# A change to a kernel

A Trainium2 kernel in raw Bass. Each change is traced through the code before it is run; then its result is given, and at the end why.

## The inputs

From the reference program:

~~~python
D_MODEL = 1024
BATCH = 1
SEQ = 1024
DEPTH = 1
N_META = 16
D_MIX = D_MODEL
LRU_WIDTH = D_MIX // 2
LRU_HEADS = 8
LRU_HEAD_DIM = LRU_WIDTH // LRU_HEADS
LRU_CONV = 4
LRU_C = 8.0
MLA_HEADS = 8
QK_NOPE = 64
QK_ROPE = 32
QK_DIM = QK_NOPE + QK_ROPE
V_DIM = (D_MIX - LRU_WIDTH) // MLA_HEADS
Q_LORA = 256
KV_LORA = 128
ROPE_THETA = 10000.0
Q_BLOCK = 128
D_FF = 2816
FFN_CONV = 3
EPS = 1e-6
NEG_INF = -1e30
IN_COLS = 2 * LRU_WIDTH + Q_LORA + KV_LORA + QK_ROPE
kernel_name = "hymba_rglru_mla_convglu_encoder"
_drawn_inputs = setup_inputs
def setup_inputs(seed: int = 0) -> dict:
    key = jax.random.key(seed)
    ks = jax.random.split(key, 32)
    f32 = jnp.float32
    def nrm(k, shape, fan_in):
        return jax.random.normal(k, shape, f32) * (fan_in ** -0.5)
    def gain(k, shape):
        return 1.0 + 0.02 * jax.random.normal(k, shape, f32)
    L = DEPTH
    a0 = jax.random.uniform(ks[10], (L, 2, LRU_WIDTH), f32, 0.9, 0.999)
    return {
        "x": jax.random.normal(ks[0], (BATCH, SEQ, D_MODEL), f32),
        "meta_tokens": jax.random.normal(ks[1], (N_META, D_MODEL), f32),
        "norm_mix_g": gain(ks[2], (L, D_MODEL)),
        "w_in": nrm(ks[3], (L, D_MODEL, IN_COLS), D_MODEL),
        "conv_lru_w": nrm(ks[4], (L, LRU_CONV, LRU_WIDTH), LRU_CONV),
        "conv_lru_b": 0.01 * jax.random.normal(ks[5], (L, LRU_WIDTH), f32),
        "lru_w_a": nrm(ks[6], (L, 2, LRU_HEADS, LRU_HEAD_DIM, LRU_HEAD_DIM), LRU_HEAD_DIM),
        "lru_b_a": 0.1 * jax.random.normal(ks[7], (L, 2, LRU_WIDTH), f32),
        "lru_w_x": nrm(ks[8], (L, 2, LRU_HEADS, LRU_HEAD_DIM, LRU_HEAD_DIM), LRU_HEAD_DIM),
        "lru_b_x": 0.1 * jax.random.normal(ks[9], (L, 2, LRU_WIDTH), f32),
        "lru_lambda": jnp.log(a0) - jnp.log1p(-a0),
        "lru_gate_g": gain(ks[11], (L, LRU_WIDTH)),
        "q_latent_g": gain(ks[12], (L, Q_LORA)),
        "w_uq": nrm(ks[13], (L, Q_LORA, MLA_HEADS * QK_DIM), Q_LORA),
        "kv_latent_g": gain(ks[14], (L, KV_LORA)),
        "w_ukv": nrm(ks[15], (L, KV_LORA, MLA_HEADS * (QK_NOPE + V_DIM)), KV_LORA),
        "q_norm_g": gain(ks[16], (L, QK_DIM)),
        "k_norm_g": gain(ks[17], (L, QK_DIM)),
        "mla_out_g": gain(ks[18], (L, MLA_HEADS * V_DIM)),
        "w_out": nrm(ks[19], (L, D_MIX, D_MODEL), D_MIX),
        "norm_ffn_g": gain(ks[20], (L, D_MODEL)),
        "w_ffn_up": nrm(ks[21], (L, D_MODEL, 2 * D_FF), D_MODEL),
        "conv_ffn_w": nrm(ks[22], (L, FFN_CONV, D_FF), FFN_CONV),
        "conv_ffn_b": 0.01 * jax.random.normal(ks[23], (L, D_FF), f32),
        "w_ffn_down": nrm(ks[24], (L, D_FF, D_MODEL), D_FF),
    }
def setup_inputs(seed=0):
    import zlib
    import numpy as np
    out = dict(_drawn_inputs(seed))
    spreads = {}
    factors = {'lru_b_a': 4.846,
     'lru_b_x': 3.138,
     'lru_gate_g': 5.191,
     'q_latent_g': 5.53,
     'kv_latent_g': 3.043,
     'q_norm_g': 5.045,
     'k_norm_g': 5.48,
     'mla_out_g': 5.512,
     'norm_ffn_g': 5.176,
     'conv_ffn_b': 8.0}
    for name, (base, spread) in spreads.items():
        noise = np.random.default_rng([zlib.crc32(name.encode()), seed]).standard_normal(out[name].shape)
        drawn = base * np.exp(spread * noise) if base else spread * noise
        out[name] = __import__('jax').numpy.asarray(drawn.astype(out[name].dtype))
    for name, factor in factors.items():
        out[name] = (out[name] * factor).astype(out[name].dtype)
    return out
~~~

## The kernel

This version passes the check below. Parts that the changes do not touch are left out, as marked.

~~~python
from contextlib import ExitStack
import numpy as np
import concourse.bass as bass
from concourse import mybir
F32 = mybir.dt.float32
F32R = mybir.dt.float32r
ACT = mybir.ActivationFunctionType
ALU = mybir.AluOpType
AX = mybir.AxisListType
P = 128
D = 1024
KD = D // P
META = 16
SEQ = 1024
T = META + SEQ
XT = SEQ // P
NT = XT + 1
LRU = 512
LF = LRU // P
# ... lines 20 to 22 left out
NOPE, ROPE = 64, 32
# ... lines 24 to 27 left out
NFF = FF // P
# ... lines 29 to 62 left out
def split_products(nc, out, w_h, w_l, x_h, x_l, first, last):
    nc.tensor.matmul(out, w_h, x_h, start=first, stop=False)
    nc.tensor.matmul(out, w_h, x_l, start=False, stop=False)
    return nc.tensor.matmul(out, w_l, x_h, start=False, stop=last)
M_SMALL = 0
M_YL = 1400
M_A = M_YL + LF * T
# ... lines 70 to 93 left out
M_LRU = M_XC1 + T
# ... lines 95 to 102 left out
def front_phase(nc, place, con, yl, qk, v, bank, dram, sem):
# ... lines 104 to 113 left out
    A, X, W = ([place(f"lru_{name}{d}", M_LRU + T * (3 * d + i), (T,)) for d in range(2)]
# ... lines 115 to 144 left out
    half = ROPE // 2
# ... lines 146 to 150 left out
        return LOAD_CH if (kind, f) in (("x", 0), ("c", 0)) else CH
# ... lines 152 to 175 left out
    def wait_read(eng, u):
        if u in act_reads:
            eng.wait_ge(sem["read_act"], act_reads.index(u) + 1)
        else:
            eng.wait_ge(sem["read_dve"], dve_reads.index(u) + 1)
    def last_user(b, n):
        return next((units[m] for m in range(n - 1, -1, -1) if bank_no[m] == b), None)
    LOADS = [(META, 0)] + [(P, META + P * i) for i in range(XT)]
# ... lines 184 to 205 left out
    with nc.Block() as block:
        @block.sync
        def _(sp):
            def load_x(j):
                if j == 0:
                    sp.dma_start(x_meta[0:META], dram["meta_tm"]).then_inc(sem["x_meta_in"], 16)
# ... lines 212 to 214 left out
                sp.dma_start(x_sb[(j - 1) % 4], dram["x_tm"][P * j - P:P * j, :]).then_inc(sem["xt_in"][(j - 1) % 4], 16)
            def load_w(n):
                if n >= 3:
                    wait_tile(sp, tiles[n - 3])
                if tiles[n][0] == "k":
                    sp.dma_start(w_raw[n % 3][:, :, 0:ROPE], dram["w_k"]).then_inc(sem["w_in"][n % 3], 16)
                else:
                    m = n if n < 7 else n - 1
                    sp.dma_start(w_raw[n % 3], dram["w_in"][m]).then_inc(sem["w_in"][n % 3], 16)
            def load_gw(f):
                if f:
                    wait_tile(sp, ("G", f - 1))
                sp.dma_start(gw_raw, dram["gate_w"][f]).then_inc(sem["gw_in"], 16)
            sp.dma_start(par, dram["par"]).then_inc(sem["par_in"], 16)
            sp.dma_start(ident, dram["ident"]).then_inc(sem["ident_in"], 16)
            load_x(0)
            load_x(1)
            sp.dma_start(mix_g, dram["mix_g"].unsqueeze(0).broadcast_to([P, D])).then_inc(sem["mix_g_in"], 16)
# ... lines 233 to 241 left out
            for name in ("gqk", "rope_c", "rope_s"):
                sp.dma_start(con[name], dram[name]).then_inc(sem["con_in"], 16)
# ... lines 244 to 258 left out
            sp.dma_start(uq_raw, dram["w_uq"].rearrange("(k p) n -> p k n", p=P)).then_inc(sem["uq_in"], 16)
            sp.dma_start(ukv_raw, dram["w_ukv"]).then_inc(sem["ukv_in"], 16)
        @block.gpsimd
        def _(pool):
# ... lines 263 to 303 left out
        def _(act):
# ... lines 305 to 312 left out
            def square_x(j):
                n, _ = LOADS[j]
# ... lines 315 to 319 left out
            def std_x(j):
                n, _ = LOADS[j]
# ... lines 322 to 359 left out
            def decay(f, between):
# ... lines 361 to 364 left out
                for d in range(2):
                    nc.scalar.activation(W[d], A[d], ACT.Tanh, bias=p2[d], scale=p2[d]).then_inc(sem["w_tanh"], 1)
# ... lines 367 to 370 left out
                for d in range(2):
                    nc.scalar.activation(A[d], A[d], ACT.Exp, bias=n4[d], scale=n4[d]).then_inc(sem["a_exp"], 1)
# ... lines 373 to 478 left out
        def _(dve):
# ... lines 480 to 488 left out
            def var_x(j):
                n, _ = LOADS[j]
# ... lines 491 to 493 left out
            def scale_x(j):
                n, _ = LOADS[j]
# ... lines 496 to 528 left out
            def low_c(k, c):
                c0, cn = chunk(("c", k, c))
                g = col("q_g", k) if k < 2 else col("kv_g", 0)
                dve.wait_ge(sem["c_hi"], c_units.index(("c", k, c)) + 1)
# ... lines 533 to 556 left out
            def recurrence(f):
# ... lines 558 to 569 left out
                nc.vector.tensor_tensor(yl[:, f, :], yl[:, f, :], W[1], ALU.add).then_inc(sem["lru_sum"], 1)
            def gate_out(f):
                dve.wait_ge(sem["lru_sum"], f + 1)
                wait_read(dve, ("g", f, 2))
                nc.vector.tensor_tensor(yl[:, f, :], yl[:, f, :], gel, ALU.mult).then_inc(sem["y_lru"], 1)
# ... lines 575 to 664 left out
            def sum_q(i):
                st = stat[0:rows(i), i % 2]
                dve.wait_ge(sem["q_squares"], i + 1)
                nc.vector.tensor_reduce(st[:, 16:24], qsq[0:rows(i)], AX.X, ALU.add).then_inc(sem["q_summed"], 1)
            def sum_k(i):
                st = stat[0:rows(i), i % 2]
                dve.wait_ge(sem["k_squares"], i + 1)
                nc.vector.tensor_reduce(st[:, 24:32], ksq[0:rows(i)], AX.X, ALU.add).then_inc(sem["k_summed"], 1)
# ... lines 673 to 710 left out
        def _(pe):
# ... lines 712 to 718 left out
            def transpose_x(j):
                n, _ = LOADS[j]
# ... lines 721 to 740 left out
            def gate_products(f):
                pe.wait_ge(sem["gw_lo"], f + 1)
                pe.wait_ge(sem["xc_lo"], f + 1)
                for u in units_of("G", f):
                    _, _, d, w, c = u
# ... lines 746 to 808 left out
M_YM = M_2
M_ATT = M_YM + (KD // 2) * (SEQ + 2)
SLOTS = NT
STACK = 80
PAIRS = XT // 2
NB = 7
PC = NB * (KD // 2) * P
M_XH = M_YL
M_H = M_XH + PAIRS * PC
M_R1 = M_H + XT * D
M_XL = M_YM + (KD // 2) * (SEQ + 2) - 2 * PC
M_R2 = M_XL + PAIRS * PC
M_WO = M_R1
# ... lines 822 to 829 left out
def attention_out_phase(nc, place, con, qk, v, yl, ym, res_t, x_h, x_l, up_raw, s_h, s_l, halo, bank, dram, sem):
# ... lines 831 to 848 left out
    x_one = place("x_one", M_ATT + 2 * T, (T,))[QK:QK + 2]
    x_all = place("x_all", M_ATT + 4 * T + 2 * T, (T,))[QK:QK + NX]
    x_row = place("x_row", M_ATT + 2 * T, (T,), parts=NX)
    M_Z = at
    assert M_Z % 8 == 0
# ... lines 854 to 857 left out
    def s_ps(g):
        return bank(2 * (g % 2), 2)
    o_ps = bank(4, 2)
# ... lines 861 to 867 left out
    def side_jobs(h, s):
        places = [None] * 4
        for plan, head in [(PREPARE, h + 1), (META_QUERIES, h), (LRU_SUMS, h)]:
            if 0 <= head < HEADS and not (plan is META_QUERIES and h != END) and not (plan is LRU_SUMS and h != END - 2):
                for i, kind in enumerate(plan.get(s, NONE)):
                    if kind:
                        assert places[i] is None
# ... lines 875 to 878 left out
    number = {j: n for n, j in enumerate(jobs)}
# ... lines 880 to 882 left out
    def side_of(j):
        n = number[j]
        return bank([6, 7, 0, 1, 2, 3][n % 6] if n < first else 6 + (n - first) % 2, 1)
# ... lines 886 to 890 left out
    def hi_upto(j):
        return sum(HIGH.get(i[0], 0) for i in jobs[:number[j]])
# ... lines 893 to 895 left out
    gain = {w: con["par"][0:QK, COLS["qk_g"] + i:COLS["qk_g"] + i + 1] for i, w in enumerate("qk")}
# ... lines 897 to 902 left out
    def y_of(h):
        return ym[half_of(h), h // 2, 0:SEQ]
# ... lines 905 to 907 left out
    def recip_row(eng, h):
# ... lines 909 to 911 left out
        eng.dma_start(dram["recip"].rearrange("(a b) -> a b", b=XT), rs).then_inc(sem["recip_row"], 16)
        eng.wait_ge(sem["recip_row"], 16 * (h + 1))
        if h:
            eng.wait_ge(sem["y_mul"], h)
# ... lines 916 to 923 stand in the diff
    raw0 = [place(f"wo_raw0{b}", at + half * b, (half,)) for b in range(3)] + [place("wo_raw07", M_ATT, (half,))]
    at += 3 * half
    y_sq2 = place("y_sq2", M_ATT + 4 * T, (SEQ + 2,))
    yl_h = [place(f"yl_h{b}", at + half * b, (LF, P), F32R) for b in range(2)]; at += 2 * half
    yl_l = [place(f"yl_l{b}", (M_QK, M_WO + KD * half)[b], (LF, P), F32R) for b in range(2)]
# ... lines 929 to 935 stand in the diff
    y_l = [place(f"y_l{b}", at + 2048 * b + 1024, (KD, P), F32R) for b in range(2)]; at += 4096
    hn = [place(f"hn{b}", at + D * b, (D,)) for b in range(2)]; at += 2 * D
    tb = [place(f"tok_sum{b}", at + half * b, (half,)) for b in range(3)]; at += 3 * half
    fg = place("ffn_g", at, (D,)); at += D
# ... lines 940 to 946 stand in the diff
    r_y, ss2, r2 = [stat[:, NT * w:NT * w + NT] for w in range(2)], stat[:, 32:32 + NT], stat[:, 48:48 + NT]
    def out_rows(i):
        return P if i < XT else 2
    def sum_cols(w, i):
        if w:
            return ym_cols(i)
        return slice(2 + P * i, 2 + P * i + P) if i < XT else slice(0, 2)
    def yl_cols(i):
        return slice(META + P * i, META + P * i + P) if i < XT else slice(META - 2, META)
# ... lines 956 to 994 stand in the diff
        return hn[t % 2]
    def hn_source(n):
        p, name = divmod(n, NB)[0], BLOCKS[n % NB]
        a, b = hn
        return {"b11": a[:, 0:half], "b21": a[:, half:], "b22": b[:, half:], "t1": tb[0], "t3": b[:, 0:half],
# ... lines 1000 to 1003 left out
    def block_ps(n):
        return bank(4 + n % 4)
    NBLK = PAIRS * NB
    def blocks_in(t):
        if t < 2:
            return []
        if t > NT - 1:
            return list(range(NBLK - 5, NBLK))
        p, odd = divmod(t - 2, 2)
        if odd:
            return [NB * p + j for j in (2, 3, 4, 5)]
        return ([NB * p - 1] if p else []) + [NB * p, NB * p + 1]
    with nc.Block() as block:
        @block.sync
        def _(sp):
            for h in range(HEADS):
                if h == END:
                    sp.wait_ge(sem["ysum"], 4)
                    for k in range(4):
                        sp.dma_start(raw_of(k), dram["w_out"][P * k:P * k + P, 0:half]).then_inc(sem["wo_a"][k], 16)
# ... lines 1024 to 1028 left out
                if h == END:
                    sp.wait_ge(sem["side_done"], number[("tm", END)] + 1)
                    for i in range(4):
                        sp.dma_start(res_t[:, i, :], dram["x_tm"][P * i:P * i + P, :]).then_inc(sem["res_a"], 16)
                if h:
                    recip_row(sp, h - 1)
            for i in range(4, XT):
                sp.dma_start(res_t[:, i, :], dram["x_tm"][P * i:P * i + P, :]).then_inc(sem["res_b"], 16)
            sp.wait_ge(sem["s_done"], SLOTS * END)
            for k in range(LF, KD):
# ... lines 1039 to 1056 stand in the diff
            def settle(ins):
                sets[0] += 1
                ins.then_inc(sem["b_set"], 1)
# ... lines 1060 to 1068 left out
            for kind, j in ORDER:
                pieces = y_pieces(kind, j)
                for m, (y, high, low_part) in enumerate(pieces):
                    pool.wait_ge(sem["y_hi"], y_count(kind, j) - len(pieces) + m + 1)
                    nc.gpsimd.tensor_tensor(low_part, y, f32(high), ALU.subtract).then_inc(sem["y_lo"], 1)
        @block.scalar
        def _(act):
            def job(j):
# ... lines 1077 to 1106 left out
                      .then_inc(sem["side_read_act"], 1)
                    return
                else:
# ... lines 1110 to 1118 stand in the diff
                k = m % KD
# ... lines 1120 to 1126 stand in the diff
                nc.scalar.activation(sq, y, ACT.Square).then_inc(sem["ysq"], 1)
            def std_y(w):
                act.wait_ge(sem["y_var"], 2 * w + 1)
# ... lines 1130 to 1133 left out
            def out_jobs(h, s):
                if 1 <= h <= LF and s == 0:
                    if h >= 3:
                        act.wait_ge(sem["ysum"], h - 2)
                    square(y_sum if h == 1 else y_sq, yl[:, h - 1, META - 2:])
                if (h, s) == (END - 2, 3):
                    std_y(0)
                if (h, s) == (END - 2, 2):
                    act.wait_ge(sem["side_done"], number[("ys", END - 2)] + 1)
                    act.wait_ge(sem["y_mul"], 4)
                    square(y_sum[:, 0:SEQ], ym[:, 0, 0:SEQ])
                if (h, s) == (END - 2, 4):
                    act.wait_ge(sem["ysum"], 3)
                    square(y_sq[:, 0:SEQ], ym[:, 1, 0:SEQ])
                if h == END - 1 and s >= 5:
                    split_w(s - 5)
                if (h, s) == (END, 1):
                    split_y("L", 0)
                if (h, s) == (END, 2):
                    act.wait_ge(sem["wo_lo"], 4)
                if (h, s) == (END, 3):
                    act.wait_ge(sem["y_mul"], 6)
                    square(y_sq2[:, 0:SEQ], ym[:, 2, 0:SEQ])
                if h == END and s in (2, 4, 5, 7, 8):
                    split_y("L", {2: 1, 4: 2, 5: 3, 7: 4, 8: 5}[s])
# ... lines 1159 to 1192 left out
            for m in range(LF, KD):
                split_w(m)
            split_y("L", 6)
            split_y("L", 7)
# ... lines 1197 to 1219 stand in the diff
                    act.wait_ge(sem["tok_sum"], 4 * p + 4)
                nc.scalar.activation(hn_of(t)[0:n], res(i)[0:n], ACT.Square, accum_out=ss2[0:n, t:t + 1]).then_inc(sem["h_sq"], 1)
            def std_h(t):
                n = out_rows(second[t])
                act.wait_ge(sem["h_var"], t + 1)
                nc.scalar.activation(ss2[0:n, t:t + 1], ss2[0:n, t:t + 1], ACT.Sqrt).then_inc(sem["h_std"], 1)
# ... lines 1226 to 1238 stand in the diff
                square_h(t)
                for n in blocks[1:1 if t == NT - 2 else 3]:
                    high_h(n)
                std_h(t)
                for n in blocks[1 if t == NT - 2 else 3:]:
                    high_h(n)
                if t == 1:
                    act.wait_ge(sem["up_in"][0], 16)
                    nc.scalar.activation(s_h[0], up_raw[:, 0].rearrange("p (k n) -> p k n", k=4), ACT.Copy)\
                      .then_inc(sem["up_hi"], 1)
            act.wait_ge(sem["halo_t"], 1)
            nc.scalar.activation(halo, bank(0)[:, 0:2 * KD].rearrange("p (k n) -> p k n", n=2)[:, :, 1], ACT.Copy)\
              .then_inc(sem["halo_in"], 1)
        @block.vector
        def _(dve):
# ... lines 1254 to 1264 left out
            def split_w(m):
                k = m % KD
                g = par[:, COLS["out_g"] + k:COLS["out_g"] + k + 1]
                dve.wait_ge(sem["wo_hi"], m + 1)
                if m == KD:
                    dve.wait_ge(sem["wo_mm"], XT + 1)
                nc.vector.scalar_tensor_tensor(out=wo(m // KD, k)[1], in0=raw_of(m), scalar=g,
                                               in1=f32(wo(m // KD, k)[0]), op0=ALU.mult, op1=ALU.subtract)\
                  .then_inc(sem["wo_lo"], 1)
            def sum_y(n, squares, sq, k):
                dve.wait_ge(sem["ysq"], squares)
                if n > 1:
                    dve.wait_ge(sem["ysum"], n - 1)
                w = SEQ if n > 3 else SEQ + 2
                nc.vector.tensor_tensor(y_sum[:, 0:w], y_sum[:, 0:w], sq[:, 0:w], ALU.add).then_inc(sem["ysum"], 1)
            def add(u, ps, w, i, c):
                n = out_rows(i)
                cs = slice(half * c, half * c + half)
                nc.vector.scalar_tensor_tensor(out=res(i)[0:n, cs], in0=ps[0:n], scalar=r_y[w][0:n, i:i + 1],
                                               in1=res(i)[0:n, cs], op0=ALU.mult, op1=ALU.add).then_inc(sem["h_done"], 1)
            def add_lru(j):
                dve.wait_ge(sem["wo_mm"], j + 1)
# ... lines 1287 to 1291 left out
            def out_jobs(h, s):
# ... lines 1293 to 1298 left out
                if h == END and s == 0:
                    split_w(0)
                    split_w(1)
                if h == END and s == 1:
                    split_w(2)
                    split_w(3)
                if (h, s) == (END, 4):
                    sum_y(5, 7, y_sq2, 2)
                if (h, s) == (HEADS, 1):
                    split_w(4)
                    split_w(5)
                    add_lru(4)
            def job(j):
# ... lines 1312 to 1329 left out
                elif kind == "am":
                    s3 = side[:, 0:XT * META].rearrange("p (i n) -> p i n", n=META)
                    link(nc.vector.tensor_reduce(mx3[:, 2 * XT:3 * XT], s3, AX.X, ALU.max))
                    wait_read(dve, ("a15", h))
                    ins = nc.vector.tensor_reduce(mx_all, mx3.rearrange("p (c t) -> p t c", c=3), AX.X, ALU.max)
# ... lines 1335 to 1340 left out
                elif kind == "xo":
                    link(nc.vector.tensor_tensor(x_v[0:VD, 1, :], side[0:VD, 0:2 * NX], x_v[0:VD, 0, :], ALU.add))
                    x4 = x_v[0:VD, 1, :].rearrange("p (h w c) -> p h w c", w=2, c=2)
                    for o in range(2):
                        ins = nc.vector.tensor_tensor(ym[VD * o:VD * o + VD, :, SEQ:SEQ + 2], x4[:, o::2, 0],
# ... lines 1346 to 1351 left out
            for h, s in steps:
# ... lines 1353 to 1381 left out
                if h >= 1 and s == (4 if h < HEADS else 2):
                    dve.wait_ge(sem["sums_in"], 16 * h)
                    nc.vector.reciprocal(rs, rs).then_inc(sem["sums_recip"], 1)
                    if h == HEADS:
                        split_w(6)
                        split_w(7)
# ... lines 1388 to 1392 left out
                if h == HEADS - 1 and s == 1:
                    dve.wait_ge(sem["x_in"], 16 * HEADS)
                    x_m = x_v[QK:QK + NX, 3, 0:1]
                    link(nc.vector.tensor_reduce(x_m, x_all, AX.X, ALU.max))
                    nc.vector.tensor_scalar(x_m, x_m, -SCALE, None, ALU.mult).then_inc(sem["x_max"], 1)
                if h == HEADS - 1 and s == 3:
                    dve.wait_ge(sem["x_exp"], 1)
                    link(nc.vector.tensor_reduce(x_v[0:NX, 3, 1:2], x_row, AX.X, ALU.add))
                    link(nc.vector.reciprocal(x_v[0:NX, 3, 2:3], x_v[0:NX, 3, 1:2]))
                    nc.vector.tensor_scalar(x_row, x_row, x_v[0:NX, 3, 2:3], None, ALU.mult).then_inc(sem["x_prob"], 1)
                out_jobs(h, s)
# ... lines 1404 to 1431 stand in the diff
                nc.vector.tensor_scalar(ss2[0:n, t:t + 1], ss2[0:n, t:t + 1], 1.0 / D, EPS, ALU.mult, ALU.add)\
                  .then_inc(sem["h_var"], 1)
            def normalise(t):
                i = second[t]
                n = out_rows(i)
# ... lines 1437 to 1440 left out
            def token_sums(p):
# ... lines 1442 to 1445 left out
                nc.vector.tensor_tensor(tb[0], b[:, 0:half], a[:, 0:half], ALU.subtract).then_inc(sem["tok_sum"], 1)
                dve.wait_ge(sem["tok_sum"], 4 * p + 1)
                nc.vector.tensor_tensor(b[:, 0:half], b[:, half:], b[:, 0:half], ALU.subtract).then_inc(sem["tok_sum"], 1)
                nc.vector.tensor_tensor(tb[1], b[:, half:], tb[0], ALU.subtract).then_inc(sem["tok_sum"], 1)
                dve.wait_ge(sem["tok_sum"], 4 * p + 3)
                nc.vector.tensor_tensor(tb[2], a[:, half:], tb[1], ALU.subtract).then_inc(sem["tok_sum"], 1)
            def low_h(n):
                dve.wait_ge(sem["hn_hi"], n + 1)
# ... lines 1454 to 1465 stand in the diff
                var_h(t)
                for n in blocks[early:3 if early == 2 else 1]:
                    low_h(n)
                normalise(t)
                if t % 2:
                    token_sums(t // 2)
                for n in blocks[3 if early == 2 else 1:]:
                    low_h(n)
                if t == 1:
                    dve.wait_ge(sem["up_hi"], 1)
                    nc.vector.tensor_tensor(s_l[0], up_raw[:, 0].rearrange("p (k n) -> p k n", k=4), f32(s_h[0]),
                                            ALU.subtract).then_inc(sem["up_lo"], 1)
        @block.tensor
        def _(pe):
            def tile_of(i):
                return slice(P * i, P * i + P) if i < XT else slice(SEQ, T)
            def job(j):
# ... lines 1483 to 1506 left out
                elif kind == "ys":
                    pe.wait_ge(sem["ysum"], 3)
                    ins = sums_y(0, side)
# ... lines 1510 to 1530 left out
            def meta_pv(m):
                side = side_of(("xo", HEADS - 1))
                if m == 0:
                    wait_read(pe, ("xt", HEADS - 1))
                    pe.wait_ge(sem["h_done"], 2)
# ... lines 1536 to 1540 left out
            def sums_y(w, ps):
                for j in range(NT):
                    ins = nc.tensor.matmul(ps[0:out_rows(j), 2 * j:2 * j + 2], y_sum[:, sum_cols(w, j)], ones[:, 0:2],
                                           start=True, stop=True)
                return ins
            def lru_products(j, k):
                if k == 0:
                    pe.wait_ge(sem["y_lo"], y_count("L", j))
# ... lines 1549 to 1554 left out
                    else:
                        pe.wait_ge(sem["h_done"], {1: 1, 3: 3, 4: 4, 6: 5, 7: 6}[j])
                if j == 0:
                    pe.wait_ge(sem["wo_lo"], k + 1)
                yh, y_lo = split_of("L", j)
                ins = split_products(nc, lru_bank(j), yh[:, k, :], y_lo[:, k, :], *wo(0, k), k == 0, k == LF - 1)
                if k == LF - 1:
                    ins.then_inc(sem["wo_mm"], 1)
# ... lines 1563 to 1615 left out
                    if 0 <= g - 2 < G:
                        pv(g - 2, c)
                    place_job(h, s, js, 2 + c)
# ... lines 1619 to 1647 stand in the diff
                    pe.wait_ge(sem["hn"], 2 * p + (1 if b < 2 else 2))
                else:
                    pe.wait_ge(sem["tok_sum"], 4 * p + b - 2)
# ... lines 1651 to 1679 stand in the diff
            pe.wait_ge(sem["h_done"], 4 * NT)
            for k in range(KD):
                ins = nc.tensor.transpose(bank(0)[:, 2 * k:2 * k + 2], hn_of(NT - 1)[0:2, P * k:P * k + P], ident[0:2, 0:2])
            ins.then_inc(sem["halo_t"], 1)
def ffn_phase(nc, place, con, h, x_h, x_l, up_raw, s_h, s_l, halo, bank, dram, out, sem):
    at = M_R2 + 3072
# ... lines 1686 to 1702 left out
    assert at <= WORDS and M_R1 + 1544 <= M_XL, at
    up_first = [place(f"up_first{e}", M_R2 + 3072 + 2560 + (2 * D + 2 * SEQ) * e + 2 * D, (SEQ,)) for e in range(2)]
# ... lines 1705 to 1707 left out
    GROUPS = NFF // 2
    NU = 2 * XT
    raw = [up_raw[:, b].rearrange("p (k n) -> p k n", k=4) for b in range(4)]
# ... lines 1711 to 1722 left out
    def acc(j, a):
        b = PRODUCTS[j][2]
        return bank(a if b == 0 else b)
# ... lines 1726 to 1745 left out
    def over_groups(eng, first, steady, last):
        first(0)
        with eng.Fori(1, GROUPS - 1) as g:
            steady(g)
        last(GROUPS - 1)
    with nc.Block() as block:
        @block.sync
        def _(sp):
            def load(n, b):
                sp.dma_start(up_raw[:, b], dram["w_up"][bass.ds(n, 1), b].rearrange("o p n -> p (o n)"))\
                  .then_inc(sem["up_in"][b], 16)
# ... lines 1757 to 1778 left out
            for n in range(NU):
                i, c = TILES[n // 2], n % 2
                sp.wait_ge(sem["dn_read"], reads(GROUPS - 1, n + 1))
# ... lines 1782 to 1785 left out
        def _(pool):
# ... lines 1787 to 1793 left out
        def _(act):
# ... lines 1795 to 1798 left out
            def raw_in(b, g, a):
                act.wait_ge(sem["up_in"][b], 32 * g + 16 * a + 16)
# ... lines 1801 to 1839 left out
            def tap(g, m):
                ready(act, "acc_dve", dve_reads(g, 0, E12))
                if m == 0:
                    ready(act, "a_lo", 4 * g)
                    act.wait_ge(sem["halo_mm"], g + 1)
                    for e in range(2):
                        nc.scalar.activation(gs[e][:, 1:2], bank(1)[:, 2 * e:2 * e + 1], ACT.Copy).then_inc(sem["halo_in"], 1)
# ... lines 1847 to 1905 left out
        def _(dve):
# ... lines 1907 to 1917 left out
            def sum_s1(g, a):
                ready(dve, "pr_mm", products(g, a, P5 - 7))
                for b in (A21, A22):
                    dve.wait_ge(sem["up_in"][b], 32 * g + 16 * a + 16)
# ... lines 1922 to 1949 left out
            def halo_part(g, c):
                if c == 0:
                    if not isinstance(g, int) or g:
                        dve.wait_ge(sem["halo_mm"], g)
                    dve.wait_ge(sem["up_in"][A11], 32 * g + 16)
                    dve.wait_ge(sem["up_in"][A21], 32 * g + 16)
                else:
                    dve.wait_ge(sem["up_in"][A12], 32 * g + 16)
                    dve.wait_ge(sem["up_in"][A22], 32 * g + 16)
                blocks = up_raw.rearrange("p (m c) n -> p m c n", c=2)[:, :, c, :]
# ... lines 1960 to 1992 left out
            def add_down(g, n):
# ... lines 1994 to 1998 left out
                nc.vector.tensor_tensor(r, bank(4 + n % 4), r, ALU.add).then_inc(sem["dn_read"], 1)
# ... lines 2000 to 2081 left out
        def _(pe):
# ... lines 2083 to 2158 left out
def build(nc, dram, out):
    with ExitStack() as ctx:
        place = Place(nc)
        con = constants(place)
        sem = {n: ctx.enter_context(nc.semaphore(n)) for n in SEMS}
        sem["xt_in"] = [ctx.enter_context(nc.semaphore(f"xt_in{b}")) for b in range(4)]
        sem["wo_a"] = [ctx.enter_context(nc.semaphore(f"wo_a{b}")) for b in range(4)]
        sem["wo_in"] = [ctx.enter_context(nc.semaphore(f"wo_in{b}")) for b in range(4)]
        sem["up_in"] = [ctx.enter_context(nc.semaphore(f"up_in{b}")) for b in range(4)]
# ... lines 2168 to 2170 left out
        def bank(b, n=1):
            return all_banks[:, 512 * b:512 * (b + n)]
        yl = place("y_lru", M_YL, (LF, T))
        qk = place("qk", M_QK, (NT, 2 * HEADS * QK))
        v = place("v", M_V, (NT, HEADS * VW), F32R)
        front_phase(nc, place, con, yl, qk, v, bank, dram, sem)
        ym = place("y_mla", M_YM, (KD // 2, SEQ + 2))
        h = place("h", M_H, (XT, D))
        x_h, x_l, up_raw, s_h, s_l = norm_maps(place)
        halo = place("halo", con["late"], (KD,))
        attention_out_phase(nc, place, con, qk, v, yl, ym, h, x_h, x_l, up_raw, s_h, s_l, halo, bank, dram, sem)
        ffn_phase(nc, place, con, h, x_h, x_l, up_raw, s_h, s_l, halo, bank, dram, out, sem)
# ... lines 2183 to 2231 left out
def kernel(**inputs):
# ... lines 2233 to 2235 left out
    arrays, dram = {}, {}
    for name, a in _pack(inputs).items():
        arrays[f"in_{name}"] = a
        dram[name] = nc.dram_tensor(f"in_{name}", a.shape, mybir.dt.from_np(a.dtype), kind="ExternalInput").ap()
    dram["recip"] = nc.dram_tensor("recip", (SEQ,), F32, kind="Internal").ap()
# ... lines 2241 to 2244 left out
~~~

## The check

Each version is built for the chip and then run in the instruction-level simulator with its race detector on. The run must end, and the outputs must be finite and agree with the reference within bounds. A version can fail by a data race, a semaphore race, a deadlock, NaN or inf, wrong values, a read of memory that it has not written, or a refusal by the build. The simulator fills memory that was never written with NaN and refuses most reads of bytes that still belong to an earlier tile.

## Change 1, to the kernel above

~~~diff
--- before.py
+++ after.py
@@ -916,8 +916,12 @@
         eng.dma_start(rb, dram["recip"].unsqueeze(0).broadcast_to([VD, SEQ])).then_inc(sem["recip_in"], 16)
     half = D // 2
     wo_l1 = place("wo_l1", M_WO, (KD, half), F32R)
-    wo_h0 = [place("wo_h0_lru", M_WO, (LF, half), F32R), place("wo_h0_mla", M_A, (LF, half), F32R)]
-    wo_l0 = [place("wo_l0_lru", M_WO + LF * half, (LF, half), F32R), place("wo_l0_mla", M_A + LF * half, (LF, half), F32R)]
+    wo_h0 = [place(f"wo_h0{k}", M_WO + half * k, (half,), F32R) for k in range(LF)] +\
+            [place(f"wo_h0{LF + k}", M_A + half * k, (half,), F32R) for k in range(LF)]
+    wo_l0 = [place(f"wo_l0{k}", M_WO + half * (LF + k), (half,), F32R) for k in range(LF)] +\
+            [place(f"wo_l0{LF}", M_A + half * LF, (half,), F32R)] +\
+            [place(f"wo_l0{LF + k}", M_R2 + half * k, (half,), F32R) for k in range(1, LF)]
+    assert M_A + half * (LF + 1) <= M_XH + 2 * PC
     at = M_Z
     y_sum = place("y_sum", at, (SEQ + 2,)); at += 1032
     y_sq = place("y_sq", at, (SEQ + 2,))
@@ -929,7 +933,7 @@
     raw03 = place("wo_raw03", at - half, (half,))
     y_sqx = place("y_sqx", M_QK + half, (LF, 2))
     assert at <= WORDS and M_WO + (KD + 1) * half <= M_2 and M_QK + half + 8 <= M_H
-    raw1 = [place(f"wo_raw1{b}", M_ATT + (T if b < 2 else 3 * T) + half * (b % 2), (half,)) for b in range(4)]
+    raw1 = [place(f"wo_raw1{b}", M_ATT + (1, 3, 5, 6)[b // 2] * T + half * (b % 2), (half,)) for b in range(KD)]
     at = M_R2 + 3072
     wo_h1 = place("wo_h1", at, (KD, half), F32R); at += KD * half
     y_h = [place(f"y_h{b}", at + 2048 * b, (KD, P), F32R) for b in range(2)]
@@ -940,7 +944,7 @@
     hm = place("h_meta", at, (D,), parts=2); at += D
     assert at <= WORDS
     def wo(c, k):
-        return (wo_h1[:, k, :], wo_l1[:, k, :]) if c else (wo_h0[k // LF][:, k % LF, :], wo_l0[k // LF][:, k % LF, :])
+        return (wo_h1[:, k, :], wo_l1[:, k, :]) if c else (wo_h0[k], wo_l0[k])
     ymeta_h, ymeta_l = (place(f"y_meta_{n}", con["late"] + 304 + 16 * b, (KD, 2), F32R) for b, n in enumerate("hl"))
     par, ones = con["par"], con["ones"]
     stat = con["stat"].rearrange("p a b -> p (a b)")
@@ -956,39 +960,37 @@
     def ym_cols(i):
         return slice(P * i, P * i + P) if i < XT else slice(SEQ, SEQ + 2)
     second = [i for p in range(PAIRS - 1, -1, -1) for i in (p, p + PAIRS)] + [XT]
-    ORDER = [("L", j) for j in range(XT)] + [("X", 0)] + [("M", j) for j in range(XT)] +\
-            [("P", j) for j in range(XT)]
+    ORDER = [("L", j) for j in range(XT)] + [("X", 0)] + [("T", t) for t in range(XT)]
+    GROUPS = [("M", 0), ("M", 1), ("A", 0), ("B", 0), ("A", 1), ("B", 1)]
+    for t in range(2, NT):
+        GROUPS += {6: [("M", 6), ("M", 7), ("M", XT)], 7: [], XT: []}.get(t, [("M", t)]) + [("A", t), ("B", t)]
     def y_count(kind, j):
         n = ORDER.index((kind, j)) + 1
-        return n + len([1 for k, _ in ORDER[:n] if k in "XP"])
-    Y_ALL = y_count("P", XT - 1)
-    FIRST = 2 * XT + 2
+        return n + len([1 for k, _ in ORDER[:n] if k in "XT"])
+    def upto(kind, t):
+        return XT + 1 + GROUPS.index((kind, t)) + 1
+    Y_ALL = y_count("T", XT - 1)
+    ALL = XT + 1 + len(GROUPS)
     def split_of(kind, j):
         if kind == "L":
             return yl_h[j % 2], yl_l[j % 2]
         if kind == "X" or j == XT:
             return ymeta_h, ymeta_l
-        if kind == "M":
-            return y_h[j % 2][:, LF:, :], y_l[j % 2][:, LF:, :]
         return y_h[j % 2], y_l[j % 2]
     def y_pieces(kind, j):
-        i = second[j] if kind == "P" else XT if kind == "X" else j
+        i = {"L": j, "X": XT, "T": second[j]}[kind]
         n = out_rows(i)
         yh, y_lo = split_of(kind, j)
         if kind == "L":
             return [(yl[:, :, yl_cols(i)], yh[:, :, 0:n], y_lo[:, :, 0:n])]
-        if kind == "M":
-            return [(ym[:, :, ym_cols(i)], yh[:, :, 0:n], y_lo[:, :, 0:n])]
-        return [(yl[:, :, yl_cols(i)], yh[:, 0:LF, 0:n], y_lo[:, 0:LF, 0:n]),
-                (ym[:, :, ym_cols(i)], yh[:, LF:, 0:n], y_lo[:, LF:, 0:n])]
+        return [(ym[:, :, ym_cols(i)], yh[:, LF:, 0:n], y_lo[:, LF:, 0:n]),
+                (yl[:, :, yl_cols(i)], yh[:, 0:LF, 0:n], y_lo[:, 0:LF, 0:n])]
     side_x, side_y = side_of(("xt", END)), side_of(("xo", END))
     L_SLOT = {3: 0, 4: 1, 6: 2, 7: 3}
     def lru_bank(j):
         return side_y if j in (0, 1, 5, 7) else side_x
-    def pair_of(u):
-        return 2 * (u % 2)
     def raw_of(m):
-        return raw03 if m == 3 else raw0[m % 4] if m < KD else raw1[m % 4]
+        return raw03 if m == 3 else raw0[m % 4] if m < KD else raw1[m - KD]
     def res(i):
         return res_t[:, i, :] if i < XT else hm
     def hn_of(t):
@@ -1039,18 +1041,20 @@
                 sp.wait_ge(sem["wo_lo"], k - LF + 1)
                 sp.dma_start(raw0[k % 4], dram["w_out"][P * k:P * k + P, 0:half]).then_inc(sem["wo_a"][k % 4], 16)
             sp.wait_ge(sem["s_done"], G)
-            for k in range(4):
+            for k in range(LF):
                 sp.dma_start(raw1[k], dram["w_out"][P * k:P * k + P, half:]).then_inc(sem["wo_in"][k], 16)
             recip_row(sp, END)
             sp.wait_ge(sem["wo_mm"], XT)
             sp.wait_ge(sem["wo_lo"], KD)
+            for k in range(LF, KD):
+                sp.dma_start(raw1[k], dram["w_out"][P * k:P * k + P, half:]).then_inc(sem["wo_a"][k - LF], 16)
             sp.dma_start(hm, dram["meta_tm"][META - 2:META, :]).then_inc(sem["res_in"], 16)
             sp.dma_start(fg, dram["ffn_g"]).then_inc(sem["res_in"], 16)
-            for b in range(4):
+            sp.wait_ge(sem["wo_lo"], 2 * KD)
+            sp.dma_start(up_raw[:, 0, :], dram["w_up"][0, 0]).then_inc(sem["up_in"][0], 16)
+            sp.wait_ge(sem["wo_mm"], upto("M", XT))
+            for b in range(1, 4):
                 sp.dma_start(up_raw[:, b, :], dram["w_up"][0, b]).then_inc(sem["up_in"][b], 16)
-            for k in range(4, KD):
-                sp.wait_ge(sem["wo_lo"], KD + k - 3)
-                sp.dma_start(raw1[k % 4], dram["w_out"][P * k:P * k + P, half:]).then_inc(sem["wo_in"][k % 4], 16)
         @block.gpsimd
         def _(pool):
             sets = [0]
@@ -1110,9 +1114,8 @@
                     return
                 ins.then_inc(sem["side_hi"], 1)
             def split_y(kind, j):
-                before_it = {"L": j - 1, "M": XT + j, "X": 0, "P": 2 * XT + j + (j > 1)}[kind]
-                if j >= 2 or kind == "P":
-                    act.wait_ge(sem["wo_mm"], before_it)
+                if j >= 2:
+                    act.wait_ge(sem["wo_mm"], j - 1 if kind == "L" else upto("B", j - 2))
                 for y, high, _ in y_pieces(kind, j):
                     nc.scalar.activation(high, y, ACT.Copy).then_inc(sem["y_hi"], 1)
             def split_w(m):
@@ -1120,7 +1123,7 @@
                 if m < KD:
                     act.wait_ge(sem["wo_a"][k % 4], 16 * (k // 4 + 1))
                 else:
-                    act.wait_ge(sem["wo_in"][k % 4], 16 * (k // 4 + 1))
+                    act.wait_ge(sem["wo_in" if k < LF else "wo_a"][k % LF], 16 if k < LF else 48)
                 g = par[:, COLS["out_g"] + k:COLS["out_g"] + k + 1]
                 nc.scalar.activation(wo(m // KD, k)[0], raw_of(m), ACT.Copy, scale=g).then_inc(sem["wo_hi"], 1)
             def square(sq, y):
@@ -1197,23 +1200,20 @@
             wait_read(act, ("xo", END))
             split_y("X", 0)
             square(y_sqx, ym[:, :, SEQ:])
+            for k in range(LF):
+                split_w(KD + k)
             act.wait_ge(sem["y_mul"], HEADS)
-            split_y("M", 0)
+            split_y("T", 0)
             act.wait_ge(sem["ysum"], 5)
             square(y_sq2[:, 0:SEQ], ym[:, 3, 0:SEQ])
-            split_y("M", 1)
-            split_w(KD)
-            split_w(KD + 1)
+            split_y("T", 1)
+            for k in range(LF, KD):
+                split_w(KD + k)
             std_y(1)
-            for j in range(2, XT):
-                split_y("M", j)
-                split_w(KD + j)
-            split_y("P", 0)
-            split_y("P", 1)
             def square_h(t):
                 i = second[t]
                 n = out_rows(i)
-                act.wait_ge(sem["h_done"], 2 * (NT + t) + 2)
+                act.wait_ge(sem["h_done"], upto("B", t))
                 if t >= 2:
                     p = t // 2 - 1
                     act.wait_ge(sem["hn_t"], NB * p + (5 if t % 2 else 2))
@@ -1226,13 +1226,14 @@
             def high_h(n):
                 act.wait_ge(sem["hn_t"], n + 1)
                 if n == 0:
-                    act.wait_ge(sem["wo_mm"], FIRST)
+                    act.wait_ge(sem["wo_mm"], XT + 1)
                 if n == 2 * NB:
                     act.wait_ge(sem["y_lo"], Y_ALL)
+                    act.wait_ge(sem["wo_mm"], upto("M", XT))
                 nc.scalar.activation(piece(x_h, n), block_ps(n), ACT.Copy).then_inc(sem["hn_hi"], 1)
             for t in range(NT):
                 if t + 2 < XT:
-                    split_y("P", t + 2)
+                    split_y("T", t + 2)
                 blocks = blocks_in(t + 1)
                 for n in blocks[0:1]:
                     high_h(n)
@@ -1404,28 +1405,22 @@
             add_lru(7)
             sum_y(6, 9, y_sq2, 3)
             nc.vector.tensor_reduce(y_sum[:, SEQ:], y_sqx.rearrange("p k c -> p c k"), AX.X, ALU.add).then_inc(sem["ysum"], 1)
-            split_w(KD)
+            for k in range(LF):
+                split_w(KD + k)
             dve.wait_ge(sem["yss_mm"], 1)
             var_y(1, side_x).then_inc(sem["y_var"], 1)
-            split_w(KD + 1)
+            split_w(KD + LF)
             recip_y(1)
-            dve.wait_ge(sem["h_done"], XT)
-            for j in range(XT):
-                dve.wait_ge(sem["wo_mm"], XT + j + 2)
-                add(j, bank(j % 4), 1, j, 0)
-                if j >= 2:
-                    split_w(KD + j)
+            for k in range(LF + 1, KD):
+                split_w(KD + k)
             dve.wait_ge(sem["res_in"], 32)
-            dve.wait_ge(sem["wo_mm"], FIRST)
-            for w in range(2):
-                add(XT, bank(4 + w), w, XT, 0)
-                dve.wait_ge(sem["h_done"], 2 * XT + w + 1)
-            def add_groups(u):
-                i = second[u - NT]
-                dve.wait_ge(sem["wo_mm"], FIRST + u - NT + 1)
-                for w in range(2):
-                    add(u, bank(pair_of(u) + w), w, i, 1)
-                    dve.wait_ge(sem["h_done"], 2 * u + w + 1)
+            dve.wait_ge(sem["wo_mm"], XT + 1)
+            add(XT, bank(4), 0, XT, 0)
+            def add_group(kind, t):
+                c, w = (0, 1) if kind == "M" else (1, 0) if kind == "A" else (1, 1)
+                dve.wait_ge(sem["wo_mm"], upto(kind, t))
+                dve.wait_ge(sem["h_done"], upto("A", t) if kind == "B" else XT + 1)
+                add(0, bank(GROUPS.index((kind, t)) % 4), w, second[t], c)
             def var_h(t):
                 n = out_rows(second[t])
                 dve.wait_ge(sem["h_sq"], t + 1)
@@ -1454,12 +1449,13 @@
                 if n == 2 * NB:
                     dve.wait_ge(sem["y_lo"], Y_ALL)
                 if n == 3 * NB:
-                    dve.wait_ge(sem["wo_mm"], FIRST + NT)
+                    dve.wait_ge(sem["wo_mm"], ALL)
                 nc.vector.tensor_tensor(piece(x_l, n), block_ps(n), f32(piece(x_h, n)), ALU.subtract)\
                   .then_inc(sem["hn_lo"], 1)
             for t in range(NT):
                 blocks = blocks_in(t + 1)
-                add_groups(NT + t)
+                for kind, u in GROUPS[GROUPS.index(("B", t - 1)) + 1 if t else 0:GROUPS.index(("B", t)) + 1]:
+                    add_group(kind, u)
                 early = 1 if t == NT - 2 else 2
                 for n in blocks[0:early]:
                     low_h(n)
@@ -1619,29 +1615,11 @@
             for j in range(4, XT):
                 for k in range(LF):
                     lru_products(j, k)
-            def meta_products(w):
-                for k in range(LF * w, LF * w + LF):
-                    ins = split_products(nc, bank(4 + w)[0:2], ymeta_h[:, k, :], ymeta_l[:, k, :], *wo(0, k),
-                                         k % LF == 0, k % LF == LF - 1)
-                ins.then_inc(sem["wo_mm"], 1)
             pe.wait_ge(sem["y_lo"], y_count("X", 0))
             pe.wait_ge(sem["o_read"], HEADS)
-            meta_products(0)
-            for j in range(XT):
-                pe.wait_ge(sem["y_lo"], y_count("M", j))
-                if j >= 4:
-                    pe.wait_ge(sem["h_done"], XT + j - 3)
-                yh, y_lo = split_of("M", j)
-                for k in range(LF):
-                    if j == 0:
-                        pe.wait_ge(sem["wo_lo"], LF + k + 1)
-                    ins = split_products(nc, bank(j % 4), yh[:, k, :], y_lo[:, k, :], *wo(0, LF + k), k == 0, k == LF - 1)
-                ins.then_inc(sem["wo_mm"], 1)
-                if j == 0:
-                    pe.wait_ge(sem["ysum"], 7)
-                    pe.wait_ge(sem["h_done"], 7)
-                    sums_y(1, side_x).then_inc(sem["yss_mm"], 1)
-            meta_products(1)
+            for k in range(LF):
+                ins = split_products(nc, bank(4)[0:2], ymeta_h[:, k, :], ymeta_l[:, k, :], *wo(0, k), k == 0, k == LF - 1)
+            ins.then_inc(sem["wo_mm"], 1)
             def transpose_block(n):
                 p, b = divmod(n, NB)
                 if BLOCKS[b][0] == "b":
@@ -1651,29 +1629,33 @@
                 if n >= 4:
                     pe.wait_ge(sem["hn_lo"], n - 3)
                 else:
-                    pe.wait_ge(sem["h_done"], 2 * NT)
+                    pe.wait_ge(sem["h_done"], XT + 1)
                 x = hn_source(n)
                 for k in range(4):
                     ins = nc.tensor.transpose(block_ps(n)[:, P * k:P * k + P], x[:, P * k:P * k + P], ident)
                 ins.then_inc(sem["hn_t"], 1)
-            for t, i in enumerate(second):
-                u = NT + t
-                n = out_rows(i)
-                yh, y_lo = split_of("P", t)
+            for q, (kind, t) in enumerate(GROUPS):
+                n = out_rows(second[t])
+                c, w = (0, 1) if kind == "M" else (1, 0) if kind == "A" else (1, 1)
+                yh, y_lo = split_of("T", t)
                 if t < XT:
-                    pe.wait_ge(sem["y_lo"], y_count("P", t))
-                pe.wait_ge(sem["h_done"], 2 * (u - 1) if t > 1 else 2 * XT - 2 * t)
-                blocks = blocks_in(t)
-                for k in range(KD):
+                    pe.wait_ge(sem["y_lo"], y_count("T", t) - (kind == "M"))
+                if q >= 4:
+                    pe.wait_ge(sem["h_done"], XT + 1 + q - 3)
+                blocks = [] if kind == "M" else blocks_in(t)[2 * w:2 * w + 2]
+                for k in range(LF):
                     if t == 0:
-                        pe.wait_ge(sem["wo_lo"], KD + k + 1)
-                    w = k // LF
-                    ins = split_products(nc, bank(pair_of(u) + w)[0:n], yh[:, k, 0:n], y_lo[:, k, 0:n], *wo(1, k),
-                                         k % LF == 0, k % LF == LF - 1)
-                    if k == KD - 1:
+                        pe.wait_ge(sem["wo_lo"], KD * c + LF * w + k + 1)
+                    ins = split_products(nc, bank(q % 4)[0:n], yh[:, LF * w + k, 0:n], y_lo[:, LF * w + k, 0:n],
+                                         *wo(c, LF * w + k), k == 0, k == LF - 1)
+                    if k == LF - 1:
                         ins.then_inc(sem["wo_mm"], 1)
                     if k % 2 and k // 2 < len(blocks):
                         transpose_block(blocks[k // 2])
+                if q == 0:
+                    pe.wait_ge(sem["ysum"], 7)
+                    pe.wait_ge(sem["h_done"], 7)
+                    sums_y(1, side_x).then_inc(sem["yss_mm"], 1)
             for n in blocks_in(NT):
                 transpose_block(n)
             pe.wait_ge(sem["hn"], NT)
~~~

### Trace

1. The hunks in order.
- Weights: `wo_h0`/`wo_l0` become per-k tiles. MLA low parts 5 to 7 move to `M_R2 + half * k`.
- `raw1` grows to 8 tiles, and `wo()` follows the new lists.
- Order: `ORDER` becomes L, X, T. `GROUPS`, `upto` and `ALL` replace `FIRST` and `pair_of`.
- SP: `raw1[4..7]` go on `wo_a`; the `up_raw` waits are new.
- ACT: `split_y` and `split_w` have new waits and order. `square_h` and `high_h` have new `h_done` and `wo_mm` targets.
- DVE: `add_group` replaces `add_groups` and the column-0 loop.
- PE: one meta product, then a loop over `GROUPS` on `bank(q % 4)` with transposes inside A and B.

2. Group indices. The list starts M0 A-free: 0 M0, 1 M1, 2 A0, 3 B0, 4 A1, 5 B1. Then t=2 holds 6 to 8, t=3 holds 9 to 11, t=4 holds 12 to 14, and t=5 holds 15 to 17. For t=6 come 18 M6, 19 M7, 20 M8, 21 A6, 22 B6. Then 23 A7, 24 B7, 25 A8, 26 B8. That is 27 groups. `wo_mm` is 8 from the LRU products, 9 after the meta product, and `ALL` = 36. `h_done` is 8 from `add_lru`, 9 after `add(XT, bank(4), 0, XT, 0)`, and 36 at the end, which equals the unchanged `h_done >= 4 * NT`.

3. Memory of the moved weights. With T=1040 and PC=3584, `M_R2` = M_ATT+7168. `wo_l0[5..7]` occupy M_ATT+7680 to M_ATT+9216. `raw1[6..7]` occupy M_ATT+6240 to M_ATT+7264, 96 words past `M_R2`. Does the first `up_raw` load hit unread raw bytes, if `up_raw` starts at `M_R2`? `sp.wait_ge(sem["wo_lo"], 2 * KD)` precedes it, so every raw tile has been read by DVE, and by ACT before that. Blocks 1 to 3 follow `wo_mm >= upto("M", XT)`, after the last use of `wo_l0`. The placement of `up_raw` and the attention tiles at 5T and above is in left-out lines, so older users there cannot be settled.

4. `M_A` = 1400+4160 = 5560; five halves end at 8120, under 1400+7168 = 8568. Taking `x_h` pairs to be filled from the last as `second` is, pairs 3 and 2 lie above 8568. The first write below that is at n=14, where `high_h` now waits for `upto("M", XT)` as well as `Y_ALL`. This is closed on that reading.

5. Raw semaphores. `wo_a[k]` receives 16 at END, 16 from k=4..7 of column 0, and 16 from `raw1`. The ACT wait of 48 meets exactly the third load.

6. Split counts. T0 is position 10 in `ORDER`, plus X and T0 in the extra count, giving 12. M0 waits `y_lo` 11, and the MLA piece is now listed first, so 11 is the MLA half. `split_y("T", 2)` waits `upto("B", 0)` = 13, the last reader of `y_h[0]`. This matches.

7. Bank reuse on PE: `pe.wait_ge(sem["h_done"], XT + 1 + q - 3)`. Group q needs groups 0 to q-4 added. q=4 asks 10, meaning M0 was added, and bank 0 is free. The arithmetic is right for four banks.

8. Can that wait cross with the transposes? Trip t=2: A2 (q=7) carries blocks 0 and 1 and needs `h_done` 13. DVE reaches 13 in its t=0 adds, and `normalise(0)` in that same trip supplies `hn` 1. No circle there.

9. Middle trip: `blocks_in(4)` = [6, 7, 8]. A4 (q=13) carries 6 and 7; B4 (q=14) carries 8 and asks `h_done` 9+11 = 20, that is groups 0 to 10. DVE at t=3 handles `blocks_in(4)` and has first added groups 9 to 11, giving 21. So block 8 is available to its `low_h(8)`.

10. Trip t=6 on PE has two additional groups, M7 and M8, ahead of A6. `blocks_in(6)`: p=2, even, so [13, 14, 15]. A6 takes `[0:2]` = 13, 14; B6 takes `[2:4]` = 15. A6 (q=21) asks 9+18 = 27; B6 (q=22) asks 9+19 = 28, which needs group 18, M6, added, since both use bank 2.

11. DVE at t=5. Its slice of `GROUPS` is indices 15 to 17, so `h_done` stands at 9+18 = 27. Then `blocks = blocks_in(6)` = [13, 14, 15] and `early` = 2. `low_h(13)` and `low_h(14)` pass, because A6 needs only 27. After `var_h(5)` comes `for n in blocks[early:3 if early == 2 else 1]`, which is `low_h(15)`. It waits `hn_hi >= 16`.

12. `hn_hi` 16 comes from ACT `high_h(15)`, in ACT's t=5 `blocks[1:3]`, which waits `hn_t >= 16`. Only PE's `transpose_block(15)` gives that, and it sits after k=1 of B6, behind `h_done >= 28`. The 28th increment is DVE's `add_group("M", 6)`, in the t=6 slice, after `low_h(15)` in DVE's stream. So DVE waits on ACT, ACT on PE, and PE on DVE.

13. Could another increment of `h_done` break the circle? All come from `add`: eight LRU, one meta, 27 groups, and the unchanged final wait of 36 uses every one. Could block 15 be transposed elsewhere? `blocks_in(NT)` gives only 23 to 27. Could DVE skip ahead? The waits lie in its own in-order stream; the Trainium skill's page on VectorE queue order (strict FIFO) leaves no such path. The circle stands on every schedule.

14. Remaining places. At t=7 `low_h(21)` waits `ALL`; A8 and B8 ask 31 and 32, which DVE's t=6 and t=7 adds would meet, and block 22 needs `hn_lo` 19, produced at t=6. That would pass if reached. `wo_l1` over the LRU weights is held by `wo_mm >= XT + 1` at m=KD. ACT's earlier `wo_h1` writes depend on left-out attention tiles, so no race is shown.

15. Weighing: the hang at PE group B6 against DVE `low_h(15)` is certain, while the unseen overlaps are only possible. The forecast is that the run stops with DVE, ACT and PE waiting on each other.

Verdict before the run: it deadlocks (chance of passing: 4 in 100).

### Result

The version deadlocked.

~~~text
DeadlockException: Deadlock detected!
simulate(): machine quiescent with 23 timeline(s) still parked — deadlock:
  core 0 I-3730: parked on SemWait { wait: SyncWait { sync_type: semaphore, id: 206, ant_name: Some("hn_t"), wait_mode: sem_ge_imm, wait_value: Some(16), wait_reg: None }, receive_overhead_ns: 8 }
  core 0 I-4713: parked on SemWait { wait: SyncWait { sync_type: semaphore, id: 207, ant_name: Some("hn_hi"), wait_mode: sem_ge_imm, wait_value: Some(16), wait_reg: None }, receive_overhead_ns: 7 }
  core 0 I-7356: parked on SemWait { wait: SyncWait { sync_type: semaphore, id: 201, ant_name: Some("h_done"), wait_mode: sem_ge_imm, wait_value: Some(28), wait_reg: None }, receive_overhead_ns: 29 }
[cut]
~~~

## Trying a fix

Steps 10 to 12 found this circle. I-3730 on `hn_t` 16 is the ACT wait of `high_h(15)`, I-4713 on `hn_hi` 16 is DVE's `low_h(15)`, and I-7356 on `h_done` 28 is PE's wait at B6. The message is cut. A repair must add M6 before `low_h(15)`.

~~~diff
--- before.py
+++ after.py
@@ -1453,7 +1453,9 @@
                 nc.vector.tensor_tensor(piece(x_l, n), block_ps(n), f32(piece(x_h, n)), ALU.subtract)\
                   .then_inc(sem["hn_lo"], 1)
+            def added(t):
+                return GROUPS.index(("M", XT) if t == 5 else ("B", t)) + 1 if t >= 0 else 0
             for t in range(NT):
                 blocks = blocks_in(t + 1)
-                for kind, u in GROUPS[GROUPS.index(("B", t - 1)) + 1 if t else 0:GROUPS.index(("B", t)) + 1]:
+                for kind, u in GROUPS[added(t - 1):added(t)]:
                     add_group(kind, u)
                 early = 1 if t == NT - 2 else 2
~~~

DVE's trip 5 now adds groups 15 to 20, so `h_done` reaches 30 before `low_h(13)`. M6, M7 and M8 ask only 24, 25 and 26 and carry no transposes, so DVE can wait for them. B6, A7 and B7 ask 28, 29 and 30; A8 and B8 ask 31 and 32, met in trip 6. The total stays 36. The main risk is an overlap, hidden until now, between the moved weights or earlier `wo_h1` writes and left-out tiles. Chance of passing: 52 in 100.

The patched version passed the check.

The run confirms that the circle is gone and that no overlap feared in the forecast showed under the checker; the patched version was not run on a chip. The patch cures the fault, though it orders more than the circle required: M6 had to be added only before `low_h(15)`, while the patch puts the adds of M6, M7 and M8 all ahead of `low_h(13)`. "A repair must add M6 before `low_h(15)`" is too strong: moving `transpose_block(15)` ahead of B6's wait is another way. The printed counts show no other place to mend.

## Why change 1 failed

Rule: a wait must not need, directly or through the waits of other engines, an increment queued behind it. The counts come from the code, and strict FIFO on ScalarE and VectorE from the Trainium skill's TensorE page. Before the change, PE at t=6 (u=15) asked `2 * (u - 1)`, while DVE's adds through t=5 had already brought `h_done` to 30. A chip would hang on the same waits (not run).

The trace in hindsight. The forecast was right, and steps 10 to 12 decided it.

Step 3 rested on unprinted placements (`up_raw`, older tiles at 5T and above), step 4 on an assumed fill order of `x_h`, and step 13 on the partly left-out `add_lru`. Step 13 also names the wrong page: strict FIFO is taken from the TensorE page. In step 14 the adds of t=6 alone bring `h_done` to 32, so those of t=7 are not needed for A8 and B8. The first result settles only the cycle. The patched version keeps the moved weights and raw tiles, and its clean run answers the overlaps of steps 3, 4 and 14 under the checker; it also confirms that the t=7 and t=8 waits of step 14 are met.

To carry over. When work groups are reordered around shared PSUM banks, compute for each group the add count it waits for and compare it with what the evacuating engine has issued before its first wait on anything produced inside or behind that group, above all where one trip gains extra groups.
